# A change to a kernel

A Trainium2 kernel in raw Bass. Each change is traced through the code before it is run; then its result is given, and at the end why.

## The inputs

From the reference program:

~~~python
D_MODEL = 1024
BATCH = 1
SEQ = 1024
DEPTH = 1
DEC_BATCH = 8
DEC_SEQ = 8
PAST_LEN = 8192
PAGE_SIZE = 128
W_LRU = D_MODEL
LRU_BLOCKS = 8
LRU_BW = W_LRU // LRU_BLOCKS
CONV_W = 4
RG_C = 8.0
GLA_HEADS = 4
GLA_DK = (D_MODEL // 2) // GLA_HEADS
GLA_DV = D_MODEL // GLA_HEADS
GATE_RANK = 16
GATE_NORM = 16.0
CHUNK = 64
IN_SIZES = [W_LRU, W_LRU, GLA_HEADS * GLA_DK, GLA_HEADS * GLA_DK,
            GLA_HEADS * GLA_DV, GLA_HEADS * GLA_DV, GATE_RANK, 2 * D_MODEL]
N_IN = sum(IN_SIZES)
IN_SPLITS = [int(s) for s in np.cumsum(IN_SIZES)[:-1]]
EPS = 1e-6
kernel_name = "hawk_gla_parallel_gated_step"
_drawn_inputs = setup_inputs
def setup_inputs(seed: int = 0) -> dict:
    key = jax.random.key(seed)
    ks = jax.random.split(key, 24)
    nrm = lambda k_, shape, s: jax.random.normal(k_, shape, jnp.float32) * s
    u = jax.random.uniform(ks[9], (DEPTH, W_LRU), jnp.float32, 0.9, 0.999)
    s = u ** (1.0 / RG_C)
    lam = jnp.log(s) - jnp.log1p(-s)
    return {
        "x_prompt": nrm(ks[0], (BATCH, SEQ, D_MODEL), 1.0),
        "x_sample": nrm(ks[1], (DEC_BATCH, DEC_SEQ, D_MODEL), 1.0),
        "state_lru_h": nrm(ks[2], (DEPTH, DEC_BATCH, W_LRU), 0.5),
        "state_lru_conv": nrm(ks[3], (DEPTH, DEC_BATCH, CONV_W - 1, W_LRU), 1.0),
        "state_gla": nrm(ks[4], (DEPTH, DEC_BATCH, GLA_HEADS, GLA_DK, GLA_DV), 0.5),
        "norm_g": 1.0 + nrm(ks[5], (DEPTH, D_MODEL), 0.01),
        "w_in": nrm(ks[6], (DEPTH, D_MODEL, N_IN), D_MODEL ** -0.5),
        "conv_w": nrm(ks[7], (DEPTH, CONV_W, W_LRU), CONV_W ** -0.5),
        "conv_b": nrm(ks[8], (DEPTH, W_LRU), 0.01),
        "w_r": nrm(ks[10], (DEPTH, LRU_BLOCKS, LRU_BW, LRU_BW), LRU_BW ** -0.5),
        "b_r": nrm(ks[11], (DEPTH, W_LRU), 0.01),
        "w_i": nrm(ks[12], (DEPTH, LRU_BLOCKS, LRU_BW, LRU_BW), LRU_BW ** -0.5),
        "b_i": nrm(ks[13], (DEPTH, W_LRU), 0.01),
        "lam": lam,
        "w_a2": nrm(ks[14], (DEPTH, GATE_RANK, GLA_HEADS * GLA_DK), GATE_RANK ** -0.5),
        "b_a": nrm(ks[15], (DEPTH, GLA_HEADS * GLA_DK), 0.01),
        "gla_norm_g": 1.0 + nrm(ks[16], (DEPTH, GLA_HEADS * GLA_DV), 0.01),
        "w_lru_o": nrm(ks[17], (DEPTH, W_LRU, D_MODEL), W_LRU ** -0.5),
        "w_gla_o": nrm(ks[18], (DEPTH, GLA_HEADS * GLA_DV, D_MODEL), (GLA_HEADS * GLA_DV) ** -0.5),
        "b_merge": nrm(ks[19], (DEPTH, 2 * D_MODEL), 0.01),
        "w_out": nrm(ks[20], (DEPTH, D_MODEL, D_MODEL), D_MODEL ** -0.5),
        "final_norm_g": 1.0 + nrm(ks[21], (D_MODEL,), 0.01),
    }
def setup_inputs(seed=0):
    import zlib
    import numpy as np
    out = dict(_drawn_inputs(seed))
    spreads = {}
    factors = {'norm_g': 3.746,
     'b_r': 38.698,
     'b_i': 26.418,
     'b_a': 24.294,
     'gla_norm_g': 46.607,
     'b_merge': 28.717,
     'final_norm_g': 30.141,
     'conv_b': 3.263}
    for name, (base, spread) in spreads.items():
        noise = np.random.default_rng([zlib.crc32(name.encode()), seed]).standard_normal(out[name].shape)
        drawn = base * np.exp(spread * noise) if base else spread * noise
        out[name] = __import__('jax').numpy.asarray(drawn.astype(out[name].dtype))
    for name, factor in factors.items():
        out[name] = (out[name] * factor).astype(out[name].dtype)
    return out
~~~

## The kernel

This version passes the check below. Parts that the changes do not touch are left out, as marked.

~~~python
import concourse.bass as bass
from concourse import mybir
from contextlib import ExitStack
F32 = mybir.dt.float32
# ... lines 5 to 10 stand in the diff
D = 1024
KT = D // P
SEQ = 1024
NSEQ, SLEN = 8, 8
STOK = NSEQ * SLEN
NTOK = SEQ + STOK
PIECE = 364
PIECES = 3
TOK = PIECE * PIECES
# ... lines 20 to 23 left out
DV = 256
VH = DV // P
RANK = 16
CHUNK = 128
# ... lines 28 to 34 stand in the diff
RG_C = 8.0
COL_X, COL_Z, COL_Q, COL_K, COL_V, COL_ZG = 0, D, 2 * D, 2 * D + 512, 3 * D, 4 * D
# ... lines 37 to 45 left out
N_GB = N_GLA + 6 * HEADS
N_YB = N_GB + 8
ONE = 1
STARTS_AT_ONE = ("wa2_lo", "ma_ok", "wo_lo", "r_tanh", "i_tanh", "ga_tanh", "zg_silu", "x_tail", "i_done", "z_silu", "hz_ok",
                 "st0_out", "st_out", "og_ok", "merged0", "merged1", "gb_tanh0", "gb_tanh1", "c_full", "c_act", "c_dve")
NTAIL = 1 + NSEQ + HIST + NSEQ * HIST
T_H, T_C = 0, 1 + NSEQ
XS = HIST + SEQ
XW = XS + NSEQ * (HIST + SLEN)
def head_steps():
    steps = [("g0", "act"), ("g1", "act"), ("g2", "act"), ("dg0", "dve"), ("dg1", "dve")]
# ... lines 57 to 63 stand in the diff
    steps += [(f"nrm{j}", "act") for j in range(PIECES)]
    return steps
def build(nc, t, out):
    ctx = ExitStack()
    with ctx:
        base = -(-nc.sbuf_base // 32) * 32
        def at(name, shape, dt, offset):
            return nc.alloc_sbuf_tensor_at(name, shape, dt, offset=base + offset)
        TILE = TOK * 4
# ... lines 73 to 79 left out
        xn = at("xn", [P, 2, KT, TOK], F32R, o_xn)
        raw = at("raw", [P, 2, KT, P], F32, o_raw)
        whi = at("whi", [P, 2, KT, P], F32R, o_hi)
        wlo = at("wlo", [P, 2, KT, P], F32R, o_lo)
        keep = at("keep", [P, KT, TOK], F32, o_keep)
        a = [o_const]
        def take(name, shape, dt, size):
            h = at(name, shape, dt, a[0])
            a[0] += -(-size // 32) * 32
            return h
        ident = take("ident", [P, P], F32, P * 4)
        vec = take("vec", [P, KT, NROW], F32, KT * NROW * 4)
        dvec = take("dvec", [P, KT, 6], F32, KT * 6 * 4)
        tiny = take("tiny", [P, 5, KT], F32, 5 * KT * 4)
        ssum = take("ssum", [P, 32], F32, 128)
        rstd = take("rstd", [P, 32], F32, 128)
# ... lines 96 to 102 stand in the diff
        wa2 = take("wa2", [3 * A2, P], F32R, P * 4)
        o_alo = a[0]
        alo = take("alo", [3 * A2, TOK], F32R, TILE)
        tails = at("tails", [P, KT, NTAIL], F32, o_alo)
        o_last = o_alo + -(-(PIECES - 1) * PIECE * 4 // 32) * 32
# ... lines 108 to 118 left out
        xcs = work("xcs", [P, 2, TOK], F32R, 2 * TILE)
# ... lines 120 to 123 left out
        tz = work("tz", [P, TOK], F32, TILE)
        sz = work("sz", [P, TOK], F32, TILE)
        hh = work("hh", [P, TOK], F32, TILE)
        fix = work("fix", [P, NSEQ], F32, NSEQ * 4)
        graw = work("graw", [P, 2, P], F32, 2 * P * 4)
        ghi = work("ghi", [P, 2, P], F32R, 2 * P * 4)
        glo = work("glo", [P, 2, P], F32R, 2 * P * 4)
# ... lines 131 to 137 left out
        qb = work("qb", [P, TOK], F32, TILE)
        kb = work("kb", [P, TOK], F32, TILE)
# ... lines 140 to 144 left out
        qk = work("qk", [P, 2, TOK], F32, 2 * TILE)
# ... lines 146 to 148 left out
        att = work("att", [P, TTILES, P], F32, TTILES * P * 4)
# ... lines 150 to 162 left out
        assert o_glaconst + 2 * NTOK * 4 <= o_work
        w[0] = o_work
        ms = (whi, wlo)
        xr = work("xr", [P, 2, D], F32, 2 * D * 4)
        yy = work("yy", [P, 2, D], F32, 2 * D * 4)
        fng = work("fng", [P, D], F32, D * 4)
        junk1 = work("junk1", [P, D], F32, D * 4)
# ... lines 170 to 175 stand in the diff
            return ap.rearrange("p (a b) -> p a b", a=PIECES)
        scratch = nc.dram_tensor("branch_a", (KT, P, TOK), F32, kind="Internal").ap()
        def sem(name):
            return ctx.enter_context(nc.semaphore(name))
        s = {n: sem(n) for n in (
            "rows_in", "ng_in", "ident_ok", "rows_T", "vec_ok", "dvec_ok", "tiny_ok", "masks_ok", "pool_step",
            "x_sq", "x_rms", "x_rstd", "x_scaled", "x_T", "x_hi", "x_lo", "pad_ok", "eps_ok",
# ... lines 183 to 207 left out
        def bank(name):
            return 6 + INDEX[name] % 2
# ... lines 210 to 218 left out
        def emptied(h, name):
            return drained_at(h, INDEX[name])
        w_in = t["w_in"][0].rearrange("(k p) n -> p k n", p=P)
        w_lo_v = t["w_lru_o"][0].rearrange("(k p) n -> p k n", p=P)
        w_go_v = t["w_gla_o"][0].rearrange("(k p) n -> p k n", p=P)
# ... lines 224 to 229 stand in the diff
            sp.wait_ge(s["y_ok"], n + 1)
            sp.dma_start(dst[r0:r0 + nr, :], yy[0:nr, n % 2, :]).then_inc(y_out[n % 2], 16)
        block = ctx.enter_context(nc.Block())
        @block.sync
        def _(sp):
            def load_x(n):
                src, r0, nr = x_rows[n]
                sp.dma_start(xt[0:nr, n, :], src[r0:r0 + nr, :]).then_inc(s_x[n % 4], 16)
# ... lines 238 to 240 left out
            sp.dma_start(raw[:, 0], w_in[:, :, COL_X:COL_X + P]).then_inc(s_raw[0], 16)
# ... lines 242 to 244 left out
            sp.dma_start(raw[:, 1], w_in[:, :, COL_Z:COL_Z + P]).then_inc(s_raw[1], 16)
# ... lines 246 to 285 left out
            for n in range(TTILES):
                if n >= 2:
                    sp.wait_ge(s["y_res"], n - 1)
                src, r0, nr = x_rows[n]
                sp.dma_start(xr[0:nr, n % 2, :], src[r0:r0 + nr, :]).then_inc(s_xr[n % 2], 16)
# ... lines 291 to 297 left out
        def _(pool):
            n = [0]
            def step(ins):
                n[0] += 1
                ins.then_inc(s["pool_step"], 1)
                pool.wait_ge(s["pool_step"], n[0])
            for name in STARTS_AT_ONE:
                pool.sem_inc(s[name], 1)
# ... lines 306 to 318 stand in the diff
            step(pool.affine_select(out=smask[0:STOK, :], in_=smask[0:STOK, :], compare_op=ALU.is_ge, fill=0.0, base=SLEN - 1,
                                    pattern=[[SLEN, NSEQ]], channel_multiplier=-1))
            step(pool.memset(ones[:, :], 1.0 / DV))
            step(pool.memset(notfirst[:, :], 1.0))
# ... lines 323 to 332 stand in the diff
        def _(pe):
            def split_product(dst, wh, wl, mh, ml, first, last):
                pe.matmul(dst, wh, mh, start=first, stop=False)
                pe.matmul(dst, wh, ml, start=False, stop=False)
# ... lines 337 to 344 stand in the diff
                pe.wait_ge(s["lo_ok"], 2 * i + (c + 1))
# ... lines 346 to 372 left out
            pe.wait_ge(s["lo_ok"], 2)
# ... lines 374 to 380 left out
            piece(0, bankA, xn, 1, SECOND)
            pe.wait_ge(s["x_lo"], TTILES - 1)
            piece(1, bankB, xn, 1)
            pe.wait_ge(s["x_lo"], TTILES)
            pe.wait_ge(s["pad_ok"], 2)
# ... lines 386 to 412 stand in the diff
            with pe.Fori(0, KT - 1) as i:
                pe.wait_ge(s["ga_tanh"], i + ONE)
                job(i, N_MIXA + 1, bankB, xn)
                pe.wait_ge(s["ga_first"], 1)
                pe.wait_ge(s["ma_ok"], i + ONE)
                pe.wait_ge(s["lo_ok"], 2 * i + (N_MIXA + 3))
# ... lines 419 to 425 left out
            pe.wait_ge(s["h_tail"], KT)
# ... lines 427 to 439 left out
            with pe.Fori(0, HEADS) as h:
                def c_step(name, emit):
                    pe.wait_ge(*drained_at(h, INDEX[name] - 2))
                    emit(bank(name)).then_inc(s["c_full"], 1)
                def gate(j):
                    def emit(b):
                        return pe.matmul(ps[:, b, 0:PIECE], wa2[:, :], alo[:, j * PIECE:(j + 1) * PIECE], start=True, stop=True)
                    c_step(f"g{j}", emit)
                def diagonal(n):
                    def emit(b):
                        for c in range(4):
                            cols = slice((4 * n + c) * P, (4 * n + c + 1) * P)
                            ins = pe.matmul(ps[:, b, c * P:(c + 1) * P], kb[:, cols], qb[:, cols], start=True, stop=True)
                        return ins
                    c_step(f"dg{n}", emit)
# ... lines 455 to 470 stand in the diff
                    return pe.matmul(ps[0:STOK, b, 128:128 + STOK], kb[:, SEQ:NTOK], qb[:, SEQ:NTOK], start=True, stop=True)
                def transposes(prefix, src, groups):
                    for name in groups:
                        g = "abc".index(name)
                        def emit(b):
                            if g == 2:
                                pe.sem_inc(s["pe_passed"], 1)
                            for n in range(4 * g, min(4 * g + 4, TTILES)):
                                nr = P if n < NCHUNK else STOK
                                ins = pe.transpose(ps[0:nr, b, (n % 4) * P:(n % 4 + 1) * P], src[:, n * P:n * P + nr], ident[:, :])
                            return ins
                        c_step(prefix + name, emit)
                def outer(n):
                    def emit(b):
                        for c in range(2):
                            ins = pe.matmul(ps[:, b, c * DV:(c + 1) * DV], kT[:, 2 * n + c, :], vv[:, 2 * n + c, :], start=True, stop=True)
                        return ins
                    c_step(f"KV{n}", emit)
                def output(g, d):
                    def emit(b):
                        for c in range(4 * g, 4 * g + 4):
                            dst = ps[:, b, (c % 4) * P:(c % 4 + 1) * P]
                            ins = pe.matmul(dst, vv[:, c, d * P:(d + 1) * P], att[:, c, :], start=True, stop=(c == 0))
                            if c > 0:
                                ins = pe.matmul(dst, st[:, c - 1, d * P:(d + 1) * P], qb[:, c * P:(c + 1) * P], start=False, stop=True)
                        return ins
# ... lines 497 to 502 left out
                def sample_output(b):
                    between = iter(range(2, KT - 1))
                    for d in range(VH):
                        lo = d * STOK
# ... lines 507 to 516 left out
                def sample_outer(n):
                    def emit(b):
                        for c in range(2):
                            dst = ps[:, b, c * DV:(c + 1) * DV]
                            pe.matmul(dst, skeys[:, 2 * n + c, :], svhi[:, :], start=True, stop=False)
                            ins = pe.matmul(dst, skeys[:, 2 * n + c, :], svlo[:, :], start=False, stop=True)
                        return ins
                    c_step(f"sKV{n}", emit)
                def mean_square(j):
                    def emit(b):
                        return pe.matmul(ps[:, b, 0:PIECE], ones[:, :], qk[:, 0, j * PIECE:(j + 1) * PIECE], start=True, stop=True)
# ... lines 528 to 577 left out
                c_step("smp", sample_levels)
                pe.wait_ge(s["kt_ok"], h + 1)
                transposes("kT", kt, "a")
# ... lines 581 to 587 stand in the diff
                part(5, bankB, 1, LATE)
                outer(2)
                outer(3)
# ... lines 591 to 596 stand in the diff
                pe.wait_ge(s["st0_in"], 16 * (h + 1))
                c_step("Os", sample_output)
# ... lines 599 to 601 left out
                part(5, bankB, 2, range(KT - 1, KT))
# ... lines 603 to 646 left out
        def _(act):
            def hi(i, c):
                act.wait_ge(s_raw[c % 2], 16 * i + 16 * (c // 2 + 1))
                if not isinstance(i, int) or c >= 2:
                    act.wait_ge(s["job_done"], 2 * i + (c - 1))
                act.activation(whi[:, c % 2], raw[:, c % 2], ACT.Copy).then_inc(s["hi_ok"], 1)
# ... lines 653 to 693 left out
            def evacuate_x(i):
# ... lines 695 to 697 left out
                act.activation(xbuf[:, XS:XW].rearrange("p (q n) -> p q n", q=NSEQ)[:, :, HIST:HIST + SLEN],
                               ps[:, bankA + 2, SEQ - 2 * PIECE:NTOK - 2 * PIECE].rearrange("p (q n) -> p q n", q=NSEQ),
                               ACT.Copy).then_inc(s["x_evac"], 1)
            def gate_hi(i):
                act.wait_ge(s["g_in"], 32 * (i + 1))
                act.activation(ghi[:, :, :], graw[:, :, :], ACT.Copy).then_inc(s["g_hi"], 1)
            def conv_hi(i):
                act.wait_ge(s["conv_step"], 8 * (i + 1))
                act.activation(xcs[:, 0, :], xc[:, :], ACT.Copy).then_inc(s["xc_hi"], 1)
            def z_tanh(i):
# ... lines 708 to 718 stand in the diff
                act.wait_ge(s["r_tanh"], i + (ONE + 1))
                act.activation(dec[:, :], tr[:, :], ACT.Exp, scale=dvec[:, i, V_NC:V_NC + 1], bias=dvec[:, i, V_NC:V_NC + 1]).then_inc(s["a_ok"], 1)
                act.activation(wt[:, :], tr[:, :], ACT.Tanh, scale=dvec[:, i, V_C:V_C + 1], bias=dvec[:, i, V_C:V_C + 1]).then_inc(s["t_ok"], 1)
            def decay_root(i):
                act.wait_ge(s["w_ok"], i + 1)
                act.activation(wt[:, :], wt[:, :], ACT.Sqrt, scale=0.25).then_inc(s["m_ok"], 1)
            hi(0, 2)
            evacuate_x(0)
            gate_hi(0)
# ... lines 728 to 745 stand in the diff
            act.activation(aw[:, :, 0:RANK], araw[:, :, :], ACT.Copy).then_inc(s["alo_hi"], 1)
            hi(0, N_MIXA + 2)
            act.wait_ge(s["hz_ok"], KT + ONE)
            act.wait_ge(s["x_tail"], KT + ONE)
            with act.Fori(0, KT - 2) as i:
                act.activation(act_s[:, 0, i, :], keep[:, i, :], ACT.Copy).then_inc(s["act_hi"], 1)
            act.wait_ge(s["job_done"], N_MIXA + 1)
            act.wait_ge(s["act_lo"], 1)
            act.activation(p3(keep[:, 0, :]), slot3(bankA), ACT.Tanh, scale=0.5, bias=dvec[:, 0, V_BMA:V_BMA + 1]).then_inc(s["ga_first"], 1)
            for k in (KT - 2, KT - 1):
                act.activation(act_s[:, 0, k, :], keep[:, k, :], ACT.Copy).then_inc(s["act_hi"], 1)
            act.wait_ge(s["act_lo"], KT)
            with act.Fori(0, KT - 1) as i:
                act.wait_ge(s["job_done"], 2 * i + (N_MIXA + 2))
                act.sem_inc(s["act_passed"], 1)
                act.activation(p3(keep[:, i + 1, :]), slot3(bankB), ACT.Tanh, scale=0.5, bias=dvec[:, i + 1, V_BMA:V_BMA + 1]).then_inc(s["ga_tanh"], 1)
# ... lines 762 to 782 left out
            with act.Fori(0, HEADS) as h:
                def job_at(c):
                    act.wait_ge(s["job_done"], 6 * h + (N_GLA + c + 1))
                def full(name):
                    act.wait_ge(s["c_full"], full_at(h, name))
# ... lines 788 to 797 left out
                def level_exp(l):
                    m = LEVELS[l]
                    n = SEQ if m > SLEVELS[0] else NTOK
                    act.wait_ge(s["lev_d"], h * len(LEVELS) + (l + 1))
                    for which, sign in ((0, -1.0), (1, 1.0)):
                        v = half(ring[l % 2][:, 0:n], m, which)
                        ins = act.activation(v, v, ACT.Exp, scale=sign / GATE_NORM)
                    ins.then_inc(s["lev_e"], 1)
# ... lines 806 to 828 left out
                act.activation(p3(kb[:, :]), slot3(bankB), ACT.Copy).then_inc(s["k_ok"], 1)
# ... lines 830 to 834 left out
                act.activation(p3(vT[:, :]), slot3(bankA), ACT.Copy).then_inc(s["vT_ok"], 1)
                hi(3 * h, N_GLA + 4)
                level_exp(3)
                value0 = lambda c, n, nr: vv[0:nr, c:c + n, 0:P]
                value1 = lambda c, n, nr: vv[0:nr, c:c + n, P:DV]
                key = lambda c, n, nr: kT[0:nr, c:c + n, :]
# ... lines 841 to 851 stand in the diff
                act.wait_ge(s["kt_d"], h + 1)
                act.activation(kt[:, 0:NTOK], kt[:, 0:NTOK], ACT.Exp, scale=1.0 / GATE_NORM).then_inc(s["kt_e"], 1)
                act.wait_ge(s["lev_qk"], len(LEVELS) * (h + 1))
                act.activation(dd[:, :], gb[:, :], ACT.Exp, scale=1.0 / GATE_NORM).then_inc(s["qb_e"], 1)
                token_tiles("vt1", value1, "bc")
                job_at(4)
# ... lines 858 to 863 stand in the diff
                for r in range(2):
                    ins = act.activation(svhi[r * STOK:(r + 1) * STOK, :], vv[0:STOK, NCHUNK, :], ACT.Copy)
                ins.then_inc(s["smp_hi"], 1)
                for g in range(2):
                    for d in range(VH):
                        full(f"O{g}{d}")
                        act.activation(oo[d][:, g * 512:(g + 1) * 512], ps[:, bank(f"O{g}{d}"), :], ACT.Copy).then_inc(s["c_act"], 1)
                def squares(cols):
                    for d in range(VH):
                        act.activation(qk[:, d, cols], oo[d][:, cols], ACT.Square).then_inc(s["o_sq"], 1)
                act.wait_ge(*emptied(h, "O11"))
# ... lines 875 to 877 left out
                act.activation(oo[1][:, SEQ:NTOK], ps[:, bank("Os"), STOK:2 * STOK], ACT.Copy).then_inc(s["c_act"], 1)
                act.wait_ge(*emptied(h, "Os"))
# ... lines 880 to 924 left out
            act.activation(ms[0][:, 0, 0:KT - 1, :], keep[:, 0:KT - 1, 0:P], ACT.Copy).then_inc(s["m_hi"], 1)
            act.wait_ge(s["job_done"], N_YB + KT)
            act.wait_ge(merged[1], KT // 2 + ONE)
            act.activation(ms[0][:, 0, KT - 1, :], keep[:, KT - 1, 0:P], ACT.Copy).then_inc(s["m_hi"], 1)
# ... lines 929 to 937 left out
        @block.vector
# ... lines 939 to 945 stand in the diff
                cols = slice(n * P, n * P + nr)
                dve.wait_ge(s["x_hi"], n + 1)
                for a in range(2):
                    ks = slice(a * KT // 2, (a + 1) * KT // 2)
                    ins = dve.tensor_tensor(xn[:, 1, ks, cols], ps[:, bankX[n % 2], :].rearrange("p a (c n) -> p a c n", n=P)[:, a, :, 0:nr],
                                            xn[:, 0, ks, cols].bitcast(F32), ALU.subtract)
# ... lines 952 to 993 left out
            def conv(i):
                dve.tensor_copy(hist[:, :, 0:HIST], vec[:, i, R_CS:NROW].rearrange("p (q n) -> p q n", q=NSEQ)).then_inc(s["hist_ok"], 1)
                dve.wait_ge(s["hist_ok"], i + 1)
                dve.wait_ge(s["x_evac"], i + 1)
                dve.wait_ge(s["i_x"], i)
                xcp = xc[:, 0:SEQ]
                xcq = xc[:, SEQ:NTOK].rearrange("p (q n) -> p q n", q=NSEQ)
                for k in range(CONV):
                    wk = vec[:, i, R_CONVW + k:R_CONVW + k + 1]
                    for which, (dst, src) in enumerate(((xcp, xbuf[:, k:k + SEQ]), (xcq, hist[:, :, k:k + SLEN]))):
                        if k == 0:
                            ins = dve.tensor_scalar(dst, src, wk, vec[:, i, R_CONVB:R_CONVB + 1], ALU.mult, ALU.add)
                        else:
                            dve.wait_ge(s["conv_step"], 8 * i + (2 * k - 1 + which))
                            ins = dve.scalar_tensor_tensor(dst, src, wk, dst, ALU.mult, ALU.add)
                        ins.then_inc(s["conv_step"], 1)
                dve.tensor_copy(tails[:, i, T_C:T_C + HIST], xbuf[:, SEQ:SEQ + HIST])
                dve.tensor_copy(tails[:, i, T_C + HIST:NTAIL].rearrange("p (q n) -> p q n", q=NSEQ),
                                hist[:, :, SLEN:SLEN + HIST]).then_inc(s["x_tail"], 1)
                dve.wait_ge(s["g_hi"], i + 1)
                dve.tensor_tensor(glo[:, :, :], graw[:, :, :], ghi[:, :, :].bitcast(F32), ALU.subtract).then_inc(s["g_lo"], 1)
# ... lines 1015 to 1024 stand in the diff
            def input_scale(i):
                dve.wait_ge(s["a_ok"], i + 1)
                dve.tensor_tensor(hh[:, :], dec[:, :], dec[:, :], ALU.mult).then_inc(s["a_sq"], 1)
# ... lines 1028 to 1034 stand in the diff
                dve.wait_ge(s["m_ok"], i + 1)
                dve.wait_ge(s["i_x"], i + 1)
                dve.tensor_tensor(ti[:, :], ti[:, :], wt[:, :], ALU.mult).then_inc(s["u_ok"], 1)
                dve.wait_ge(s["u_ok"], i + 1)
                dve.wait_ge(s["fix_step"], 3 * i + 1)
                dve.tensor_tensor(first_u, first_u, fix[:, :], ALU.add).then_inc(s["fix_step"], 1)
                dve.memset(first_a, 0.0).then_inc(s["fix_step"], 1)
                dve.wait_ge(s["fix_step"], 3 * i + 3)
# ... lines 1043 to 1064 stand in the diff
                    dve.tensor_tensor(act_s[:, 1, i, :], keep[:, i, :], act_s[:, 0, i, :].bitcast(F32), ALU.subtract).then_inc(s["act_lo"], 1)
            dve.wait_ge(s["h_tail"], KT)
            split_operand(0)
            dve.wait_ge(s["alo_hi"], 1)
            dve.tensor_tensor(aw[:, :, RANK:2 * RANK], araw[:, :, :], aw[:, :, 0:RANK].bitcast(F32), ALU.subtract).then_inc(s["alo_lo"], 1)
            dve.wait_ge(s["ga_first"], 1)
            with dve.Fori(0, KT - 1) as i:
                dve.wait_ge(s["ga_tanh"], i + ONE)
                dve.wait_ge(s["job_done"], 2 * i + (N_MIXA + 3))
                dve.scalar_tensor_tensor(p3(keep[:, i, :]), p3(keep[:, i, :]), 1.0, slot3(bankA), ALU.add, ALU.mult).then_inc(s["ma_ok"], 1)
            dve.wait_ge(s["ga_tanh"], KT - 1 + ONE)
            dve.wait_ge(s["job_done"], N_MIXA + 2 * KT)
            dve.scalar_tensor_tensor(p3(keep[:, KT - 1, :]), p3(keep[:, KT - 1, :]), 1.0, slot3(bankB), ALU.add, ALU.mult).then_inc(s["ma_ok"], 1)
            for j in range(PIECES):
                cols = slice(j * PIECE, (j + 1) * PIECE)
# ... lines 1080 to 1089 left out
            with dve.Fori(0, HEADS) as h:
                def full(name):
                    dve.wait_ge(s["c_full"], full_at(h, name))
                def distance(l):
# ... lines 1094 to 1096 left out
                    if l >= 2:
                        dve.wait_ge(s["lev_qk"], h * len(LEVELS) + (l - 1))
                    dve.tensor_tensor(ring[l % 2][:, 0:n].rearrange("p (n m) -> p n m", m=2 * m), v,
                                      v[:, :, m - 1:m].to_broadcast([P, n // (2 * m), 2 * m]), ALU.subtract).then_inc(s["lev_d"], 1)
                def level_operands(l):
                    m = LEVELS[l]
                    dve.wait_ge(s["lev_e"], h * len(LEVELS) + (l + 1))
                    if l >= 2:
                        full(f"L{l - 2}")
                    src = ring[l % 2]
                    if m in SLEVELS:
# ... lines 1108 to 1119 stand in the diff
                        dve.wait_ge(*emptied(h, n[-1]))
                    dve.sem_inc(s["dve_passed"], 1)
                def keep_level(l):
# ... lines 1123 to 1139 stand in the diff
                    mask = ident[:, :].bitcast(U32).rearrange("p (o m) -> p o m", o=1).to_broadcast([P, 4, P])
                    dve.copy_predicated(att[:, 4 * n:4 * n + 4, :], mask,
                                        ps[:, bank(f"dg{n}"), :].rearrange("p (c m) -> p c m", c=4)).then_inc(s["c_dve"], 1)
                dve.wait_ge(s["wa2_hi"], h + 1)
                dve.tensor_tensor(wa2[2 * A2:3 * A2, :], wa2_raw[2 * A2:3 * A2, :], wa2[2 * A2:3 * A2, :].bitcast(F32),
                                  ALU.subtract).then_inc(s["wa2_lo"], 1)
                dve.wait_ge(s["g_ln"], h + 1)
                dve.scalar_tensor_tensor(gb[:, :], gb[:, :], 0.0, dd[:, :], ALU.min, ALU.subtract).then_inc(s["g_ok"], 1)
                dve.wait_ge(s["g_ok"], h + 1)
                dve.tensor_tensor_scan(gb[:, :], notfirst[:, :], gb[:, :], 0.0, ALU.mult, ALU.add).then_inc(s["b_ok"], 1)
                dve.wait_ge(s["b_ok"], h + 1)
# ... lines 1151 to 1160 stand in the diff
                    level_operands(l)
                    if l + 2 < len(LEVELS):
                        distance(l + 2)
                    if l == len(LEVELS) - 2:
                        dve.wait_ge(s["lev_qk"], h * len(LEVELS) + (l + 1))
                        for c0, c1, n in ((0, SEQ, CHUNK), (SEQ, NTOK, SLEN)):
                            v = gb[:, c0:c1].rearrange("p (c n) -> p c n", n=n)
                            ins = dve.tensor_tensor(kt[:, c0:c1].rearrange("p (c n) -> p c n", n=n),
                                                    v[:, :, n - 1:n].to_broadcast([P, (c1 - c0) // n, n]), v, ALU.subtract)
                        ins.then_inc(s["kt_d"], 1)
                    keep_level(l - 1)
                keep_level(len(LEVELS) - 1)
                dve.wait_ge(s["kt_e"], h + 1)
                dve.tensor_tensor(kt[:, 0:NTOK], kt[:, 0:NTOK], kb[:, 0:NTOK], ALU.mult).then_inc(s["kt_ok"], 1)
# ... lines 1175 to 1181 stand in the diff
                    dve.sem_inc(s["dve_passed"], 1)
                dve.copy_predicated(att[0:STOK, NCHUNK, 0:STOK], ident[0:STOK, 0:STOK].bitcast(U32),
                                    ps[0:STOK, bank("smp"), 128:128 + STOK]).then_inc(s["c_dve"], 1)
                dve.wait_ge(s["qb_e"], h + 1)
                dve.tensor_tensor(qb[:, :], qb[:, :], dd[:, :], ALU.mult).then_inc(s["qb_ok"], 1)
                dve.wait_ge(s["zg_tanh"], 2 * h + 1)
                dve.scalar_tensor_tensor(p3(keep[:, 2 * h, :]), p3(vT[:, :]), 1.0, slot3(bankA), ALU.add, ALU.mult).then_inc(s["zg_silu"], 1)
                dve.wait_ge(s["dlast_ok"], h + 1)
                dve.wait_ge(s["st_out"], 16 * h + ONE)
                for n in range(NCHUNK // 2):
# ... lines 1192 to 1195 left out
                    else:
                        dve.wait_ge(*emptied(h, f"KV{n - 1}"))
                        ins = dve.scalar_tensor_tensor(st[:, 2 * n, :], st[:, 2 * n - 1, :], dlast[:, 2 * n:2 * n + 1], ps[:, b, 0:DV],
# ... lines 1199 to 1210 left out
                def add_squares(m):
                    cols = (slice(0, SEQ), slice(SEQ, TOK))[m]
# ... lines 1213 to 1215 left out
                for n in range(NSEQ // 2):
# ... lines 1217 to 1219 left out
                    for c in range(2):
                        q = 2 * n + c
                        ins = dve.scalar_tensor_tensor(st0[:, q, :], st0[:, q, :], dlast[:, NCHUNK + q:NCHUNK + q + 1],
# ... lines 1223 to 1300 left out
~~~

## The check

Each version is built for the chip and then run in the instruction-level simulator with its race detector on. The run must end, and the outputs must be finite and agree with the reference within bounds. A version can fail by a data race, a semaphore race, a deadlock, NaN or inf, wrong values, a read of memory that it has not written, or a refusal by the build. The simulator fills memory that was never written with NaN and refuses most reads of bytes that still belong to an earlier tile. The race detector takes semaphore waits and drains, with what follows from them, as order. Queue order serves between TensorE's matmuls and transposes, except in the row-tile case below; on another engine it does not order a compute instruction's write after an earlier compute instruction's read, whatever the distance. It also counts as data races, when nothing orders them, two engines on one PSUM bank and 32-partition quadrant, reads included; two matmuls from different row tiles of one tiling mode into one bank and quadrant; and two Pool instructions in which different Q7 cores both read or both write the same 16 partitions, the cores being counted from each operand's start partition. A wait on an engine's compute instruction covers its earlier compute instructions. Most reads of SBUF or PSUM bytes last written under another tensor's name are refused, padding included.

## Change 1, to the kernel above

~~~diff
--- before.py
+++ after.py
@@ -5,6 +5,7 @@
 F32R = mybir.dt.float32r
 BF16 = mybir.dt.bfloat16
 U32 = mybir.dt.uint32
+U16 = mybir.dt.uint16
 ALU = mybir.AluOpType
 ACT = mybir.ActivationFunctionType
 P = 128
@@ -28,7 +29,7 @@
 NCHUNK = SEQ // CHUNK
 TTILES = NCHUNK + 1
 LEVELS = (64, 32, 16, 8, 4, 2, 1)
-PACKED = 2
+PAIRS = NCHUNK // 2
 SLEVELS = (4, 2, 1)
 GATE_NORM = 16.0
 EPS = 1e-6
@@ -57,7 +58,7 @@
     steps += [("L0", "dve"), ("L1", "dve"), ("L2", "dve"), ("vt0a", "act"), ("vt0b", "act"), ("vt0c", "act")]
     steps += [("L3", "dve"), ("L4", "dve"), ("L5", "dve"), ("L6", "dve")]
     steps += [("vt1a", "act"), ("vt1b", "act"), ("vt1c", "act"), ("smp", "dve")]
-    steps += [("kTa", "act"), ("kTb", "act"), ("kTc", "act")]
+    steps += [("kTa", "act"), ("kTb", "act"), ("kTc", "act"), ("att0", "act"), ("att1", "act")]
     steps += [(f"KV{n}", "dve") for n in range(NCHUNK // 2)]
     steps += [(f"O{g}{d}", "act") for g in range(2) for d in range(VH)] + [("Os", "act")]
     steps += [(f"sKV{n}", "dve") for n in range(NSEQ // 2)]
@@ -96,7 +97,7 @@
         o_glaconst = a[0]
         ones = take("ones", [P, P], F32, P * 4)
         notfirst = take("notfirst", [P, TOK], BF16, TOK * 2)
-        lmask = take("lmask", [P, len(LEVELS) - PACKED, 64], F32, (len(LEVELS) - PACKED) * 64 * 4)
+        lmask = take("lmask", [P, len(LEVELS), 2, 64], BF16, len(LEVELS) * 2 * 64 * 2)
         smask = take("smask", [P, NSEQ], F32, NSEQ * 4)
         A2 = 2 * RANK
         wa2_raw = take("wa2_raw", [3 * A2, P], F32, P * 4)
@@ -170,6 +171,10 @@
         ps = ctx.enter_context(nc.psum_tensor("ps", [P, 8, 512], F32))
         bankA, bankB = 0, 3
         bankX, bankR = (slice(6, 8), slice(4, 6)), 2
+        def columns(j):
+            return slice(j * PIECE, min((j + 1) * PIECE, NTOK))
+        def part_of(b, j):
+            return ps[:, b + j, 0:columns(j).stop - columns(j).start]
         def slot3(b):
             return ps[:, b:b + PIECES, 0:PIECE]
         def p3(ap):
@@ -224,6 +229,8 @@
         x_rows = [(t["x_prompt"][0], n * P, P) for n in range(NCHUNK)] + [(t["x_sample"].rearrange("a b d -> (a b) d"), 0, STOK)]
         def half(ap, m, which):
             return ap.rearrange("p (n h m) -> p n h m", h=2, m=m)[:, :, which, :]
+        def second_halves(ap, m, w):
+            return ap.rearrange("p (i w n h m) -> p i w n h m", i=PAIRS, w=2, h=2, m=m)[:, :, w, :, 1, :]
         y_rows = [(out[0][0], n * P, P) for n in range(NCHUNK)] + [(out[1].rearrange("a b d -> (a b) d"), 0, STOK)]
         def store_y(sp, n):
             dst, r0, nr = y_rows[n]
@@ -306,13 +313,18 @@
             step(pool.memset(ident[:, :], 0.0))
             pool.affine_select(out=ident[:, :], in_=ident[:, :], compare_op=ALU.not_equal, fill=1.0, base=0,
                                pattern=[[-1, P]], channel_multiplier=1).then_inc(s["ident_ok"], 1)
-            for l, m in enumerate(LEVELS[PACKED:]):
-                mask = lmask[:, l, :]
-                step(pool.memset(mask, 1.0))
-                step(pool.affine_select(out=mask, in_=mask, compare_op=ALU.is_ge, fill=0.0, base=0,
-                                        pattern=[[-2 * m, 64 // m], [0, m]], channel_multiplier=1))
-                step(pool.affine_select(out=mask, in_=mask, compare_op=ALU.is_ge, fill=0.0, base=m - 1,
-                                        pattern=[[2 * m, 64 // m], [0, m]], channel_multiplier=-1))
+            def lo(i, c):
+                pool.wait_ge(s["hi_ok"], 2 * i + (c + 1))
+                pool.tensor_tensor(wlo[:, c % 2], raw[:, c % 2], whi[:, c % 2].bitcast(F32), ALU.subtract).then_inc(s["lo_ok"], 1)
+            lo(0, 0)
+            for l, m in enumerate(LEVELS):
+                for w in range(2):
+                    mask = lmask[:, l, w, :]
+                    step(pool.memset(mask, 1.0))
+                    step(pool.affine_select(out=mask, in_=mask, compare_op=ALU.is_ge, fill=0.0, base=-w * m,
+                                            pattern=[[-2 * m, 64 // m], [0, m]], channel_multiplier=1))
+                    step(pool.affine_select(out=mask, in_=mask, compare_op=ALU.is_ge, fill=0.0, base=(w + 1) * m - 1,
+                                            pattern=[[2 * m, 64 // m], [0, m]], channel_multiplier=-1))
             step(pool.memset(smask[0:STOK, :], 1.0))
             step(pool.affine_select(out=smask[0:STOK, :], in_=smask[0:STOK, :], compare_op=ALU.is_ge, fill=0.0, base=0,
                                     pattern=[[-SLEN, NSEQ]], channel_multiplier=1))
@@ -323,10 +335,8 @@
             step(pool.memset(notfirst[:, 0:SEQ].rearrange("p (n c) -> p n c", c=CHUNK)[:, :, 0:1], 0.0))
             step(pool.memset(notfirst[:, SEQ:NTOK].rearrange("p (n c) -> p n c", c=SLEN)[:, :, 0:1], 0.0))
             pool.memset(notfirst[:, NTOK:TOK], 0.0).then_inc(s["masks_ok"], 1)
-            def lo(i, c):
-                pool.wait_ge(s["hi_ok"], 2 * i + (c + 1))
-                pool.tensor_tensor(wlo[:, c % 2], raw[:, c % 2], whi[:, c % 2].bitcast(F32), ALU.subtract).then_inc(s["lo_ok"], 1)
-            with pool.Fori(0, (N_YB + KT) // 2) as i:
+            lo(0, 1)
+            with pool.Fori(1, (N_YB + KT) // 2) as i:
                 lo(i, 0)
                 lo(i, 1)
         @block.tensor
@@ -337,8 +347,8 @@
                 return pe.matmul(dst, wl, mh, start=False, stop=last)
             def piece(c, b, mov, j, ks=range(KT)):
                 for k in ks:
-                    cols = slice(j * PIECE, (j + 1) * PIECE)
-                    ins = split_product(ps[:, b + j, 0:PIECE], whi[:, c % 2, k, :], wlo[:, c % 2, k, :],
+                    cols = columns(j)
+                    ins = split_product(part_of(b, j), whi[:, c % 2, k, :], wlo[:, c % 2, k, :],
                                         mov[:, 0, k, cols], mov[:, 1, k, cols], k == 0, k == KT - 1)
                 return ins
             def job(i, c, b, mov):
@@ -386,27 +396,29 @@
             pe.wait_ge(s["vec_ok"], 1)
             piece(0, bankA, xn, 2).then_inc(s["job_done"], 1)
             piece(1, bankB, xn, 2).then_inc(s["job_done"], 1)
-            def gate_pair(i, evacuated):
+            def gate_pair(i, evacuated, gates):
                 pe.wait_ge(s["xc_lo"], i + 1)
                 pe.wait_ge(s["g_lo"], i + 1)
-                pe.wait_ge(s["z_silu"], i + (ONE + 1))
-                for g, b in ((1, bankB), (0, bankA)):
+                for g in gates:
+                    b = (bankA, bankB)[g]
                     if g == 0:
                         pe.wait_ge(s["x_evac"], evacuated)
                         pe.wait_ge(s["r_tanh"], i + ONE)
+                    else:
+                        pe.wait_ge(s["z_silu"], i + (ONE + 1))
                     for j in range(PIECES):
-                        cols = slice(j * PIECE, (j + 1) * PIECE)
-                        ins = split_product(ps[:, b + j, 0:PIECE], ghi[:, g, :], glo[:, g, :], xcs[:, 0, cols], xcs[:, 1, cols],
+                        cols = columns(j)
+                        ins = split_product(part_of(b, j), ghi[:, g, :], glo[:, g, :], xcs[:, 0, cols], xcs[:, 1, cols],
                                             True, True)
                     ins.then_inc(s["r_done"] if g == 0 else s["i_done"], 1)
             with pe.Fori(0, KT - 1) as i:
                 pe.wait_ge(s["x_evac"], i + 1)
                 pe.wait_ge(s["r_tanh"], i + ONE)
                 job(i, N_LRU + 2, bankA, xn)
-                gate_pair(i, i + 2)
+                gate_pair(i, i + 2, (1, 0))
                 pe.wait_ge(s["i_tanh"], i + (ONE + 1))
                 job(i, N_LRU + 3, bankB, xn)
-            gate_pair(KT - 1, KT)
+            gate_pair(KT - 1, KT, (0, 1))
             pe.wait_ge(s["r_tanh"], KT + ONE)
             job(0, N_MIXA, bankA, xn)
             pe.wait_ge(s["i_tanh"], KT + ONE)
@@ -455,16 +467,17 @@
                 def level(l):
                     pe.wait_ge(s["lev_qk"], h * len(LEVELS) + (l + 1))
                     def emit(b):
-                        if l < PACKED:
-                            for c in range(0, SEQ // 2, P):
-                                ins = pe.matmul(ps[:, b, c:c + P], qk[:, l % 2, c:c + P], qk[:, l % 2, SEQ // 2 + c:SEQ // 2 + c + P],
-                                                start=True, stop=True)
-                            return ins
-                        for c in range(NCHUNK):
-                            tile = qk[:, l % 2, c * P:(c + 1) * P]
-                            ins = pe.matmul(ps[:, b, c * 64:(c + 1) * 64], tile, half(tile, LEVELS[l], 1), start=True, stop=True)
+                        for i in range(PAIRS):
+                            ins = pe.matmul(ps[:, b, i * P:(i + 1) * P], qk[:, l % 2, 2 * i * P:(2 * i + 1) * P],
+                                            qk[:, l % 2, (2 * i + 1) * P:(2 * i + 2) * P], start=True, stop=True)
                         return ins
                     c_step(f"L{l}", emit)
+                def turn(n):
+                    def emit(b):
+                        for i in range(2):
+                            ins = pe.transpose(ps[:, b, i * P:(i + 1) * P], att[:, 4 * n + 2 * i + 1, :], ident[:, :])
+                        return ins
+                    c_step(f"att{n}", emit)
                 def sample_levels(b):
                     for l, m in enumerate(SLEVELS):
                         pe.matmul(ps[0:STOK, b, 32 * l:32 * l + 32], qks[:, l, :], half(qks[:, l, :], m, 1), start=True, stop=True)
@@ -581,7 +594,10 @@
                 start_job(5)
                 part(5, bankB, 0)
                 transposes("kT", kt, "bc")
+                pe.wait_ge(*emptied(h, "L6"))
+                turn(0)
                 part(5, bankB, 1, EARLY)
+                turn(1)
                 pe.wait_ge(*emptied(h, "kTc"))
                 outer(0)
                 outer(1)
@@ -591,6 +607,7 @@
                 part(5, bankB, 2, range(2))
                 pe.wait_ge(s["qb_ok"], h + 1)
                 for g in range(2):
+                    pe.wait_ge(*emptied(h, "att1"))
                     pe.wait_ge(*emptied(h, f"KV{2 * g + 1}"))
                     for d in range(VH):
                         output(g, d)
@@ -708,11 +725,12 @@
                 act.wait_ge(s["job_done"], 2 * i + 2)
                 act.wait_ge(s["z_silu"], i + ONE)
                 act.activation(p3(tz[:, :]), slot3(bankB), ACT.Tanh, scale=0.5).then_inc(s["z_tanh"], 1)
-            def gates_tanh(i):
+            def i_gate_tanh(i):
                 act.wait_ge(s["dvec_ok"], 1)
                 act.wait_ge(s["i_done"], i + (ONE + 1))
                 act.wait_ge(s["hz_ok"], i + ONE)
                 act.activation(p3(ti[:, :]), slot3(bankB), ACT.Tanh, scale=0.5, bias=dvec[:, i, V_BI:V_BI + 1]).then_inc(s["i_tanh"], 1)
+            def r_gate_tanh(i):
                 act.wait_ge(s["r_done"], i + 1)
                 act.activation(p3(tr[:, :]), slot3(bankA), ACT.Tanh, scale=0.5, bias=dvec[:, i, V_BR:V_BR + 1]).then_inc(s["r_tanh"], 1)
             def decay(i):
@@ -728,18 +746,26 @@
             z_tanh(0)
             hi(0, 3)
             conv_hi(0)
-            with act.Fori(0, KT - 1) as i:
+            def act_step(i):
                 act.wait_ge(s["job_done"], 2 * i + 3)
                 evacuate_x(i + 1)
-                gates_tanh(i)
+                i_gate_tanh(i)
+                r_gate_tanh(i)
                 hi(i, 4)
                 gate_hi(i + 1)
                 decay(i)
                 conv_hi(i + 1)
+            with act.Fori(0, KT - 2) as i:
+                act_step(i)
                 decay_root(i)
                 z_tanh(i + 1)
                 hi(i, 5)
-            gates_tanh(KT - 1)
+            act_step(KT - 2)
+            z_tanh(KT - 1)
+            decay_root(KT - 2)
+            hi(KT - 2, 5)
+            r_gate_tanh(KT - 1)
+            i_gate_tanh(KT - 1)
             decay(KT - 1)
             decay_root(KT - 1)
             act.wait_ge(s["alo_in"], 16)
@@ -841,11 +867,11 @@
                 token_tiles("vt0", value0, "a")
                 level_exp(4)
                 token_tiles("vt0", value0, "bc")
+                level_exp(5)
+                level_exp(6)
                 job_at(3)
                 act.activation(p3(vT[:, :]), slot3(bankB), ACT.Copy).then_inc(s["vT_ok"], 1)
                 hi(3 * h, N_GLA + 5)
-                level_exp(5)
-                level_exp(6)
                 token_tiles("vt1", value1, "a")
                 act.activation(dlast[:, 0:NCHUNK], gb[:, CHUNK - 1:SEQ:CHUNK], ACT.Exp, scale=1.0 / GATE_NORM)
                 act.activation(dlast[:, NCHUNK:NCHUNK + NSEQ], gb[:, SEQ + SLEN - 1:NTOK:SLEN], ACT.Exp, scale=1.0 / GATE_NORM).then_inc(s["dlast_ok"], 1)
@@ -858,6 +884,10 @@
                 act.activation(p3(vT[:, :]), slot3(bankA), ACT.Tanh, scale=0.5).then_inc(s["zg_tanh"], 1)
                 hi(3 * h, N_GLA + 6)
                 token_tiles("kT", key, "abc")
+                for n in range(2):
+                    full(f"att{n}")
+                    act.activation(att[:, 4 * n + 1:4 * n + 4:2, :], ps[:, bank(f"att{n}"), 0:2 * P].rearrange("p (c n) -> p c n", n=P),
+                                   ACT.Copy).then_inc(s["c_act"], 1)
                 act.wait_ge(s["qb_ok"], h + 1)
                 act.wait_ge(*emptied(h, "kTc"))
                 act.activation(skey[0:STOK, :], kT[0:STOK, NCHUNK, :], ACT.Copy)
@@ -939,7 +969,8 @@
         def _(dve):
             dve.memset(ssum[:, 31:32], EPS).then_inc(s["eps_ok"], 1)
             dve.memset(rows[:, :], 0.0).then_inc(s["pad_ok"], 1)
-            dve.memset(xn[:, :, :, NTOK:TOK].bitcast(F32), 0.0).then_inc(s["pad_ok"], 1)
+            dve.memset(xn[:, :, :, NTOK:TOK].bitcast(F32), 0.0)
+            dve.memset(ps[:, bankA + 2:bankB + 3:3, NTOK - 2 * PIECE:PIECE], 0.0).then_inc(s["pad_ok"], 1)
             dve.wait_ge(s["ng_in"], 16)
             def x_lo(n):
                 nr = x_rows[n][2]
@@ -1015,10 +1046,10 @@
             def conv_lo(i):
                 dve.wait_ge(s["xc_hi"], i + 1)
                 dve.tensor_tensor(xcs[:, 1, :], xc[:, :], xcs[:, 0, :].bitcast(F32), ALU.subtract).then_inc(s["xc_lo"], 1)
-            def z_silu(i):
+            def z_silu(i, dst):
                 dve.wait_ge(s["hz_ok"], i + ONE)
                 dve.wait_ge(s["z_tanh"], i + 1)
-                dve.scalar_tensor_tensor(p3(sz[:, :]), p3(tz[:, :]), 1.0, slot3(bankB), ALU.add, ALU.mult).then_inc(s["z_silu"], 1)
+                dve.scalar_tensor_tensor(p3(dst[:, :]), p3(tz[:, :]), 1.0, slot3(bankB), ALU.add, ALU.mult).then_inc(s["z_silu"], 1)
             def gated_input(i):
                 dve.wait_ge(s["i_tanh"], i + (ONE + 1))
                 dve.scalar_tensor_tensor(ti[:, :], ti[:, :], 1.0, xc[:, :], ALU.add, ALU.mult).then_inc(s["i_x"], 1)
@@ -1028,7 +1059,7 @@
                 dve.wait_ge(s["a_sq"], i + 1)
                 dve.wait_ge(s["t_ok"], i + 1)
                 dve.scalar_tensor_tensor(wt[:, :], hh[:, :], 1.0, wt[:, :], ALU.add, ALU.mult).then_inc(s["w_ok"], 1)
-            def recurrence(i):
+            def recurrence(i, gate):
                 first_a = dec[:, SEQ:NTOK:SLEN]
                 first_u = ti[:, SEQ:NTOK:SLEN]
                 dve.tensor_tensor(fix[:, :], first_a, vec[:, i, R_H0:R_H0 + NSEQ], ALU.mult).then_inc(s["fix_step"], 1)
@@ -1043,22 +1074,28 @@
                 dve.tensor_tensor_scan(hh[:, :], dec[:, :], ti[:, :], 0.0, ALU.mult, ALU.add).then_inc(s["h_ok"], 1)
                 dve.wait_ge(s["h_ok"], i + 1)
                 dve.wait_ge(s["z_silu"], i + (ONE + 1))
-                dve.tensor_tensor(keep[:, i, :], hh[:, :], sz[:, :], ALU.mult).then_inc(s["hz_ok"], 1)
+                dve.tensor_tensor(keep[:, i, :], hh[:, :], gate[:, :], ALU.mult).then_inc(s["hz_ok"], 1)
                 dve.tensor_copy(tails[:, i, T_H:T_H + 1], hh[:, SEQ - 1:SEQ])
                 dve.tensor_copy(tails[:, i, T_H + 1:T_H + 1 + NSEQ], hh[:, SEQ + SLEN - 1:NTOK:SLEN]).then_inc(s["h_tail"], 1)
             conv(0)
-            z_silu(0)
+            z_silu(0, sz)
             conv_lo(0)
-            with dve.Fori(0, KT - 1) as i:
+            with dve.Fori(0, KT - 2) as i:
                 gated_input(i)
                 conv(i + 1)
                 input_scale(i)
                 conv_lo(i + 1)
-                recurrence(i)
-                z_silu(i + 1)
+                recurrence(i, sz)
+                z_silu(i + 1, sz)
+            gated_input(KT - 2)
+            conv(KT - 1)
+            conv_lo(KT - 1)
+            input_scale(KT - 2)
+            z_silu(KT - 1, tz)
+            recurrence(KT - 2, sz)
             gated_input(KT - 1)
             input_scale(KT - 1)
-            recurrence(KT - 1)
+            recurrence(KT - 1, tz)
             def split_operand(first):
                 with dve.Fori(0, KT) as i:
                     dve.wait_ge(s["act_hi"], i + (first + 1))
@@ -1108,12 +1145,11 @@
                         dst = qks[:, SLEVELS.index(m), :]
                         dve.tensor_tensor(half(dst, m, 0), half(kb[:, SEQ:NTOK], m, 0), half(src[:, SEQ:NTOK], m, 0), ALU.mult)
                         dve.tensor_tensor(half(dst, m, 1), half(qb[:, SEQ:NTOK], m, 1), half(src[:, SEQ:NTOK], m, 1), ALU.mult)
-                    if l < PACKED:
-                        dsts = [qk[:, l % 2, r * (SEQ // 2):(r + 1) * (SEQ // 2)].rearrange("p (n m) -> p n m", m=m) for r in range(2)]
-                    else:
-                        dsts = [half(qk[:, l % 2, 0:SEQ], m, r) for r in range(2)]
-                    dve.tensor_tensor(dsts[0], half(kb[:, 0:SEQ], m, 0), half(src[:, 0:SEQ], m, 0), ALU.mult)
-                    dve.tensor_tensor(dsts[1], half(qb[:, 0:SEQ], m, 1), half(src[:, 0:SEQ], m, 1), ALU.mult).then_inc(s["lev_qk"], 1)
+                    dve.tensor_tensor(half(qk[:, l % 2, 0:SEQ], m, 0), half(kb[:, 0:SEQ], m, 0), half(src[:, 0:SEQ], m, 0), ALU.mult)
+                    for w in range(2):
+                        ins = dve.tensor_tensor(second_halves(qk[:, l % 2, 0:SEQ], m, 1 - w), second_halves(qb[:, 0:SEQ], m, w),
+                                                second_halves(src[:, 0:SEQ], m, w), ALU.mult)
+                    ins.then_inc(s["lev_qk"], 1)
                 def order(name):
                     n = [x for x, e in STEPS[:INDEX[name]] if e == "dve"]
                     if n:
@@ -1123,17 +1159,12 @@
                     m = LEVELS[l]
                     full(f"L{l}")
                     order(f"L{l}")
-                    if l < PACKED:
-                        blocks = P // m
-                        for n in range(blocks):
-                            c, q = n * 2 // blocks, n % (blocks // 2)
-                            ins = dve.tensor_copy(att[2 * m * q:2 * m * q + m, c:NCHUNK:2, 2 * m * q + m:2 * m * (q + 1)],
-                                                  ps[n * m:(n + 1) * m, bank(f"L{l}"), :].rearrange("p (c t) -> p c t", t=P)[:, :, n * m:(n + 1) * m])
-                        ins.then_inc(s["c_dve"], 1)
-                        return
-                    dst = att[:, 0:NCHUNK, :].rearrange("p c (q h m) -> p c q h m", h=2, m=m)[:, :, :, 1, :]
-                    mask = lmask[:, l - PACKED, :].bitcast(U32).rearrange("p (o q m) -> p o q m", o=1, m=m).to_broadcast([P, NCHUNK, 64 // m, m])
-                    dve.copy_predicated(dst, mask, ps[:, bank(f"L{l}"), :].rearrange("p (c q m) -> p c q m", c=NCHUNK, m=m)).then_inc(s["c_dve"], 1)
+                    for w in range(2):
+                        dst = att[:, w:NCHUNK:2, :].rearrange("p i (q h m) -> p i q h m", h=2, m=m)[:, :, :, 1 - w, :]
+                        mask = lmask[:, l, w, :].bitcast(U16).rearrange("p (o q m) -> p o q m", o=1, m=m).to_broadcast([P, PAIRS, 64 // m, m])
+                        src = ps[:, bank(f"L{l}"), :].rearrange("p (i q h m) -> p i q h m", i=PAIRS, h=2, m=m)[:, :, :, 1 - w, :]
+                        ins = dve.copy_predicated(dst, mask, src)
+                    ins.then_inc(s["c_dve"], 1)
                 def keep_diagonal(n):
                     full(f"dg{n}")
                     order(f"dg{n}")
@@ -1151,10 +1182,12 @@
                 dve.wait_ge(s["c_full"], h * NSTEP + ONE)
                 distance(0)
                 distance(1)
+                dve.memset(att[:, 1:NCHUNK:2, :], 0.0).then_inc(s["att_zero"], 1)
                 dve.wait_ge(s["q_ok"], h + 1)
                 dve.wait_ge(s["k_ok"], h + 1)
                 level_operands(0)
                 distance(2)
+                dve.wait_ge(s["att_zero"], h + 2)
                 keep_diagonal(0)
                 keep_diagonal(1)
                 for l in range(1, len(LEVELS)):
@@ -1175,7 +1208,7 @@
                 full("smp")
                 order("smp")
                 for l, m in enumerate(SLEVELS):
-                    mask = lmask[0:STOK, LEVELS.index(m) - PACKED, 0:32].bitcast(U32).rearrange("p (q m) -> p q m", m=m)
+                    mask = lmask[0:STOK, LEVELS.index(m), 0, 0:32].bitcast(U16).rearrange("p (q m) -> p q m", m=m)
                     dve.copy_predicated(half(att[0:STOK, NCHUNK, 0:STOK], m, 1), mask,
                                         ps[0:STOK, bank("smp"), 32 * l:32 * l + 32].rearrange("p (q m) -> p q m", m=m)).then_inc(s["att_step"], 1)
                     dve.wait_ge(s["att_step"], 3 * h + (l + 1))
~~~

### Trace

1. The diff in order.
 - Constants: U16 added, PAIRS = 4 replaces PACKED, steps att0 and att1 inserted after kTc.
 - lmask becomes BF16 [P, 7, 2, 64]. `columns`, `part_of` and `second_halves` are added.
 - Pool: `lo(0, 0)` precedes the masks, `lo(0, 1)` follows them, and the Fori starts at 1. Masks gain an index w.
 - PE: the last piece covers columns 728:1088. `gate_pair` takes a gate order. `level` multiplies chunk pairs. `turn` transposes odd att tiles, with waits on L6 and att1.
 - ACT: gate tanh is split in two, the last LRU steps are peeled, two level_exp calls move, and att0/att1 are copied back.
 - DVE: a memset of PSUM banks 2 and 5 is added. `z_silu` and `recurrence` take a buffer, and the last LRU steps are peeled. Level operands and keeps are rewritten, and the odd att tiles are zeroed per head.

2. Pool order. `lo(0, 0)` waits hi_ok >= 1 and `lo(0, 1)` waits hi_ok >= 2. The Fori from 1 continues with 3 and 4, so lo_ok still rises in job order. Each mask write goes through `step`, which waits pool_step, and `masks_ok` follows last. Whether ACT waits for masks before its first hi is in left-out lines; the masks shown are used only in the later GLA part.

3. Masks. For w the two selects keep p - 2mq - wm >= 0 and (w+1)m - 1 + 2mq - p >= 0. With m = 64 that is rows 0..63 for w = 0 and rows 64..127 for w = 1. BF16 1.0 viewed as U16 is nonzero, and its element count matches the copied data. lmask takes 7*2*64*2 = 1792 bytes against 1280, small growth.

4. Does the pairing give the right products? The even tile holds its own keys in first halves and the odd chunk's queries in second halves; the odd tile holds its keys and the even chunk's queries. The product therefore has even [key, query] at (first, second) and odd [query, key] at (second, first). `keep_level` takes half 1 - w with mask w, matching both. The four products fill 4*128 = 512 fp32, one bank. Odd tiles come out transposed, which `turn` reverses. The indexing agrees.

5. The att traffic. `turn(0)` reads tiles 1 and 3 after L6 is emptied, and ACT overwrites 1 and 3 after `full("att0")`; `output` waits for att1. For the per-head memset, the preceding `c_full >= h * NSTEP + ONE` includes every PE step of earlier heads, c_full starting at 1, so the earlier output reads are finished. Two added steps keep the bank parity of KV and later, and PE's queue uses the order kTc, att0, att1, KV0. The first memset of att stands in left-out lines.

6. Unwritten pad columns. Pieces now write 360 columns of banks 2 and 5, and slot3 reads 364. DVE zeroes 360:364 of both banks at the start. The Trainium skill's PSUM page says first_mm clears bits and leaves unwritten bytes' data, so the pad stays readable. bankX[1] covers banks 4 and 5, so x transposes may leave finite x values in bank 5's pad; the LRU scan reaches the pad after every real token. Whether the row transposes into bank 2 follow this memset depends on left-out PE lines.

7. The peeled ACT part. Fori(0, KT - 2) covers i = 0..5, then `act_step(6)` runs: evacuate_x(7), both gates of 6, hi(6,4), gate_hi(7), decay(6), conv_hi(7). Then come z_tanh(7), decay_root(6), hi(6,5), r and i gates of 7. z_tanh(7) needs job_done >= 16 and z_silu >= 8. z_silu starts at 1 and gains 7 from z_silu(0)..z_silu(6), the last of them at the end of DVE trip i = 5. That wait is met, once PE's job bankB of i = 6 has finished; it needs i_tanh >= 8, supplied by i_gate_tanh(6).

8. The peeled DVE part: gated_input(6), conv(7), conv_lo(7), input_scale(6), z_silu(7, tz), recurrence(6, sz). conv_lo(7) needs xc_hi >= 8 from conv_hi(7) in act_step(6), before ACT stops for w_ok, so moving it ahead of input_scale is harmless. input_scale(6) needs a_ok and t_ok of decay(6), also issued by then.

9. What does `z_silu(KT - 1, tz)` itself wait for? Its first line is unchanged: `dve.wait_ge(s["hz_ok"], i + ONE)`, with i = 7 a wait for 8. hz_ok is in STARTS_AT_ONE, so it starts at 1. The line that raises it is in recurrence: `dve.tensor_tensor(keep[:, i, :], hh[:, :], gate[:, :], ALU.mult).then_inc(s["hz_ok"], 1)`.
 - First trip: z_silu(0) waits 1, met by the start value. recurrence(0) makes 2, and z_silu(1) waits 2.
 - Middle trip, i = 3: recurrence(3) makes 5, and z_silu(4) waits 5.
 - Last trip, i = 5: recurrence(5) makes 7, and z_silu(6) waits 7.
 - Peeled: z_silu(7) waits 8 with hz_ok at 7. The eighth unit comes from recurrence(6), which stands after this wait on the same DVE queue.

10. Could another increment supply the eighth? ACT's later `act.wait_ge(s["hz_ok"], KT + ONE)` expects 9 once all 8 recurrences are done, so the total is 1 start plus 8 recurrences with no spare. A spare unit would also have let the passing code's z_silu overwrite sz before its reader was finished. The old loop called z_silu(i + 1) after recurrence(i), which met the same wait. The change gives z_silu(7) its own buffer tz so that it can go first, yet the wait still asks for recurrence(6).

11. Consequence. DVE stops before recurrence(6). ACT passes z_tanh(7), decay_root(6) and hi(6,5), and r_gate_tanh(7) can follow PE's g = 0. PE then waits in g = 1 for z_silu >= 9, which has 8. ACT waits in i_gate_tanh(7) for i_done. No engine can move.

12. Weighing. The bank 2 ordering and the mask's dtype are only possible troubles. The hz_ok wait fails on every schedule, since a queue waits on its own later instruction. The forecast is a hang at the end of the LRU part, whether reported at build or in the run.

Verdict before the run: it deadlocks (chance of passing: 3 in 100).

### Result

The version deadlocked.

~~~text
DeadlockException: Deadlock detected!
simulate(): machine quiescent with 24 timeline(s) still parked — deadlock:
  core 0 I-1004: parked on SemWait { wait: SyncWait { sync_type: semaphore, id: 131, ant_name: Some("z_silu"), wait_mode: sem_ge_imm, wait_value: Some(9), wait_reg: None }, receive_overhead_ns: 29 }
  core 0 I-194: parked on SemWait { wait: SyncWait { sync_type: semaphore, id: 119, ant_name: Some("lo_ok"), wait_mode: sem_ge_reg, wait_value: None, wait_reg: Some("SP_tmp_191") }, receive_overhead_ns: 0 }
  core 0 I-3003: parked on SemWait { wait: SyncWait { sync_type: semaphore, id: 133, ant_name: Some("i_done"), wait_mode: sem_ge_imm, wait_value: Some(9), wait_reg: None }, receive_overhead_ns: 4 }
  core 0 I-3937: parked on SemWait { wait: SyncWait { sync_type: semaphore, id: 145, ant_name: Some("hz_ok"), wait_mode: sem_ge_imm, wait_value: Some(8), wait_reg: None }, receive_overhead_ns: 11 }
[cut]
~~~

## Trying a fix

Step 9 of the trace found it: I-3937 is DVE's `z_silu(KT - 1, tz)` at `hz_ok` 8, ahead of `recurrence(KT - 2, sz)`. PE's `z_silu` 9 and ACT's `i_done` 9 follow. The wait should guard only `sz`; `hh` then needs its lost order back through `h_tail`.

~~~diff
--- before.py
+++ after.py
@@ -1048,5 +1048,6 @@
                 dve.tensor_tensor(xcs[:, 1, :], xc[:, :], xcs[:, 0, :].bitcast(F32), ALU.subtract).then_inc(s["xc_lo"], 1)
             def z_silu(i, dst):
-                dve.wait_ge(s["hz_ok"], i + ONE)
+                if dst is sz:
+                    dve.wait_ge(s["hz_ok"], i + ONE)
                 dve.wait_ge(s["z_tanh"], i + 1)
                 dve.scalar_tensor_tensor(p3(dst[:, :]), p3(tz[:, :]), 1.0, slot3(bankB), ALU.add, ALU.mult).then_inc(s["z_silu"], 1)
@@ -1095,4 +1096,5 @@
             recurrence(KT - 2, sz)
             gated_input(KT - 1)
+            dve.wait_ge(s["h_tail"], KT - 1)
             input_scale(KT - 1)
             recurrence(KT - 1, tz)
~~~

`z_tanh(KT - 1)` waits for `z_silu` 8, so `tz` stays ordered without `hz_ok`. With `z_silu` now ahead of `recurrence(KT - 2, sz)`, nothing printed orders that recurrence's copies from `hh` before `input_scale(KT - 1)` writes it; `h_tail` at 7 does, and 7 recurrences supply it. The remaining risk is what the hang hid: the untested GLA part with its 16-bit masks, and buffers that may overlap `tz`. Chance of passing: 77 in 100.

The patched version passed the check.

The pass confirms that, with the `hz_ok` wait kept only for `sz` and the `h_tail` wait added, the LRU part and what follows finish in the simulator; the patched version was not run on a chip. The patch cures the hang, keeps the separate `tz` buffer and the early `z_silu(KT - 1, tz)`, and gives up no part of the change. The `h_tail` wait follows from the printed code, but no run left it out, so no run shows that it is needed.

## Why change 1 failed

The deciding rule comes from the code: a queue cannot pass a wait when an increment that it needs stands later on the same queue and nothing else supplies it. Before the change, `z_silu(i + 1, ...)` followed `recurrence(i)`, so the unit had already been issued. That place also kept `hh` in order: the next `input_scale` came, by way of PE and ACT, after a `z_silu` queued behind the copies of `hh`.

A chip would hang as well: the queue waits on its own later instruction. No chip was run.

The trace in hindsight. The forecast was right, and by the real cause. Steps 9 and 10 decide it and hold; step 11 also foresaw the other engines' stops. The trace did not ask what else the old place of `z_silu` ordered, so the write of `hh` in `input_scale(KT - 1)` went unexamined. Steps 2, 5 and 6 left points on lines not printed: the ACT wait for masks, the first memset of att, and the order of the bank 2 memset. The failing run stops before the GLA part and so settles nothing there; the pass of the patched version settles these points for the simulator only.

To carry over. When a loop's last trip is peeled and a call moves ahead of another on the same queue, recount every wait inside the moved call against the increments issued before its new place, even where a new buffer makes the wait needless. Then ask what the call's old place had kept in order.
